# A change to a kernel

A Trainium2 kernel in raw Bass. Each change is traced through the code before it is run; then its result is given, and at the end why.

## The inputs

From the reference program:

~~~python
D_MODEL = 1024
BATCH = 1
SEQ = 256
DEPTH = 1
CHUNK = 64
Q_BLOCK = 128
A_HEADS = 8
A_HEAD_DIM = D_MODEL // 16
A_WIDTH = A_HEADS * A_HEAD_DIM
POOL_WINDOWS = (2, 4, 8, 16)
POOL_GROUPS = len(POOL_WINDOWS)
POOL_WIDTH = D_MODEL // 4
POOL_GROUP_DIM = POOL_WIDTH // POOL_GROUPS
CONV_WIDTH = D_MODEL // 4
CONV_K = 3
N_BRANCH = 3
MIX_WIDTH = A_WIDTH + POOL_WIDTH + CONV_WIDTH
D_FF = 4 * D_MODEL
RMS_EPS = 1e-6
NEG_INF = -1e30
IN_COLS = 3 * A_WIDTH + A_HEADS + POOL_WIDTH + 3 * CONV_WIDTH + N_BRANCH * D_MODEL
MIX_WIDTH_2 = D_MODEL
HEAD_DIM = 64
A_WIDTH_2 = D_MODEL // 4
B_WIDTH = D_MODEL // 2
C_WIDTH = D_MODEL // 4
A_HEADS_2 = A_WIDTH_2 // HEAD_DIM
B_HEADS = B_WIDTH // HEAD_DIM
C_GROUPS = C_WIDTH // HEAD_DIM
IN_COLS_2 = 2 * A_WIDTH_2 + 3 * B_WIDTH + 2 * C_WIDTH
CHUNK_2 = 128
MOBA_BLOCK = 256
MOBA_TOPK = 3
Q_BLK = 64
CONV_WIDTH_2 = 31
MEM_LEN = 256
X_HEADS = 4
X_HEAD_DIM = D_MODEL // X_HEADS
D_FF_2 = 4 * D_MODEL
EPS = 1e-6
def setup_inputs(seed=0):
    out = dict(first_inputs(seed))
    for name, value in second_inputs(seed + 1).items():
        if name != "x":
            out[name + "_2"] = value
    return out
def setup_inputs(seed=0):
    import zlib
    import numpy as np
    out = dict(_drawn_inputs(seed))
    spreads = {}
    factors = {'g_mix_post': 2.904,
     'g_ff_pre': 2.889,
     'g_ff_post': 3.222,
     'b_f': 64.0,
     'pool_scale': 2.904,
     'gate_ln_g_2': 14.076,
     'gate_ln_b_2': 35.165,
     'b_s_2': 25.903,
     'b_dw_2': 3.026,
     'conv_gn_b_2': 20.365,
     'conv_gn_g_2': 4.137,
     'post_ffn_g_2': 2.732}
    for name, (base, spread) in spreads.items():
        noise = np.random.default_rng([zlib.crc32(name.encode()), seed]).standard_normal(out[name].shape)
        drawn = base * np.exp(spread * noise) if base else spread * noise
        out[name] = __import__('jax').numpy.asarray(drawn.astype(out[name].dtype))
    for name, factor in factors.items():
        out[name] = (out[name] * factor).astype(out[name].dtype)
    return out
~~~

## The kernel

This version passes the check below. Parts that the changes do not touch are left out, as marked.

~~~python
from contextlib import ExitStack, contextmanager
import numpy as np
import concourse.bass as bass
import concourse.mybir as mybir
from concourse.alu_op_type import AluOpType as ALU
F32 = mybir.dt.float32
F32R = mybir.dt.float32r
ACT = mybir.ActivationFunctionType
AX = mybir.AxisListType
P = 128
D = 1024
S = 256
NT = S // P
KD = D // P
UK = 2
UN = 512
RING = 4
NEG = -1e30
EPS = 1e-6
NH, DH = 8, 64
XH, XD = 4, 256
WINDOWS = (2, 4, 8, 16)
TAPS3, TAPS31 = 3, 31
# ... lines 24 to 27 left out
COL_AT = dict(zip([n for n, _ in COLUMNS], np.cumsum([0] + [k for _, k in COLUMNS]).tolist()))
N_COLS = sum(k for _, k in COLUMNS)
G_MEM, G_MIX, B_ADA, G_FF, G_MIX2, G_X2, G_FF2 = (COL_AT[n] for n in (
    "mem_g_2", "g_mix_pre", "b_ada", "g_ff_pre", "pre_mix_g_2", "pre_x_g_2", "pre_ffn_g_2"))
W_DW, W_CONV, C_POOL, C_BDW, C_GNG, C_GNB = (COL_AT[n] for n in (
    "w_dw_2", "conv_w", "pool_scale", "b_dw_2", "conv_gn_g_2", "conv_gn_b_2"))
class Counter:
    def __init__(self, sem):
        self.sem, self.n, self.turn, self.per = sem, 0, None, 0
    def value(self):
        return self.n if self.turn is None else self.turn * self.per + self.n
def done(instruction, counter):
    instruction.then_inc(counter.sem, 1)
    counter.n += 1
    return (counter, counter.value())
def wait(engine, *marks):
    for counter, value in marks:
        engine.wait_ge(counter.sem, value)
@contextmanager
def loop(nc, turns, rates):
    starts = {c: c.n for c in rates}
    with nc.Fori(0, turns) as turn:
        for c, per in rates.items():
            c.turn, c.per = turn, per
        yield turn
        for c, per in rates.items():
            assert c.n - starts[c] == per, (c.n - starts[c], per)
    for c, per in rates.items():
        c.turn, c.n = None, starts[c] + per * turns
def as_f32(ap):
    return ap.bitcast(F32)
# ... lines 59 to 61 left out
def emit(nc, t, out, ctx):
# ... lines 63 to 73 left out
    h_f32 = sb("h_f32", [KD, S])
    h_hi = sb("h_hi", [KD, S], F32R)
    h_lo = sb("h_lo", [KD, S], F32R)
    br_hi = sb("branch_hi", [KD, S], F32R)
    br_lo = sb("branch_lo", [KD, S], F32R)
    mem_k = sb("mem_k", [KD, S])
    mem_v = sb("mem_v", [NT, D])
    gates = sb("gates", [3 * KD, S])
# ... lines 82 to 84 left out
    mix = sb("mix", [KD, S])
    soft = sb("softmax", [2, 384])
# ... lines 87 to 89 left out
    pad_u = sb("pad_u", [2, 30 + S])
    win_a = gates[:, 12:14].rearrange("p a s -> p (a s)")
    win_b = gates[:, 14:16].rearrange("p a s -> p (a s)")
    ident = sb("ident", [P])
# ... lines 94 to 98 left out
    cols = sb("vector_columns", [N_COLS])
    half = sb("minus_half", [2])
    adacol = sb("ada_cols", [32])
    silu_c = sb("silu_c", [KD])
    stat = sb("stat", [32])
# ... lines 104 to 118 left out
    bank = [ctx.enter_context(nc.psum_tensor(f"bank{b}", [P, UN], F32)) for b in range(8)]
# ... lines 120 to 123 left out
    used = ctx.enter_context(nc.semaphore("used"))
    ada_used = ctx.enter_context(nc.semaphore("ada_used"))
    PE, AC, VE, PO = counter("pe_done"), counter("act_done"), counter("dve_done"), counter("pool_done")
    def arrivals(name):
        c = counter(name)
        def start(engine, dst, src):
            engine.dma_start(dst, src).then_inc(c.sem, 16)
# ... lines 131 to 133 left out
    def AV(ins):
        return done(ins, VE)
    def AA(ins):
        return done(ins, AC)
    def then_v(ins):
        m = done(ins, VE)
        wait(dve, m)
        return m
# ... lines 142 to 156 left out
    def load_slabs(u0, slabs, w, c0=0, ada0=None):
# ... lines 158 to 170 left out
    def load_pairs(u0, pairs, w, ada0, c0=0):
# ... lines 172 to 208 left out
    FF_STEPS = 8
# ... lines 210 to 220 left out
    for c0 in (2048, 512, 1024, 0, 1536):
# ... lines 222 to 228 left out
    def then_p(ins):
        m = done(ins, PO)
        wait(pool, m)
        return m
# ... lines 233 to 238 left out
    def ada_op():
# ... lines 240 to 242 left out
        unit, k = a * RING + kc // UK, kc % UK
        acc = ada_acc[:, a % 4, :]
        if k == 0:
            dve.wait_ge(ada_in[unit % 2], 16 * (unit // 2 + 1))
        w = ada_raw[:, unit % 2, k, :]
        if kc == 0:
            if ada_sum["free"][a % 4]:
                wait(dve, ada_sum["free"][a % 4])
            ins = dve.tensor_scalar(acc, w, silu_c[:, 0:1], None, ALU.mult)
        else:
            wait(dve, ada_sum["last"])
            ins = dve.scalar_tensor_tensor(out=acc, in0=w, scalar=silu_c[:, kc:kc + 1], in1=acc,
                                           op0=ALU.mult, op1=ALU.add)
        ada_sum["last"] = AV(ins)
        if k == UK - 1:
            wait(dve, ada_sum["last"])
# ... lines 259 to 263 left out
    def split(u, slot):
        first = isinstance(u, int) and u < RING
        act.wait_ge(raw_in[slot], (u - slot) * (16 // RING) + 16)
        if not first:
            act.wait_ge(used, u - (RING - 1))
        act.copy(hi[:, slot], raw[:, slot]).then_inc(hi_done, 1)
        dve.wait_ge(hi_done, u + 1)
        dve.tensor_tensor(lo[:, slot], raw[:, slot], as_f32(hi[:, slot]), ALU.subtract).then_inc(lo_done, 1)
    def split_next():
        if split_at[0] < UNITS:
            split(split_at[0], split_at[0] % RING)
            n = split_at[0] // RING
# ... lines 276 to 284 stand in the diff
            wait(pe, *bank_free[b])
            bank_free[b] = []
    def three_passes(out_ap, a_hi, a_lo, b_hi, b_lo, start, stop, skip=False):
        pe.matmul(out_ap, a_hi, b_hi, start=start, stop=False, skip_group_check=skip)
        pe.matmul(out_ap, a_hi, b_lo, start=False, stop=False, skip_group_check=skip)
        return pe.matmul(out_ap, a_lo, b_hi, start=False, stop=stop, skip_group_check=skip)
    def unit_tokens(slot, k0, in_hi, in_lo, outs, first, last, cols=slice(0, UN), start_first=True):
        for k in range(UK):
            for tt in range(NT):
                tok = slice(tt * P, tt * P + P)
                mm = three_passes(outs[tt], in_hi[:, k0 + k, tok], in_lo[:, k0 + k, tok], hi[:, slot, k, cols],
                                  lo[:, slot, k, cols], first and k == 0 and (start_first or tt == 0),
                                  last and k == UK - 1, skip=True)
        return mm
    def unit_features(slot, k0, in_hi, in_lo, banks, first, last, tiles=4):
        for k in range(UK):
            for f in range(tiles):
                o = banks[f // 2][:, (f % 2) * S:(f % 2) * S + S]
                fc = slice(f * P, f * P + P)
                mm = three_passes(o, hi[:, slot, k, fc], lo[:, slot, k, fc], in_hi[:, k0 + k, :], in_lo[:, k0 + k, :],
# ... lines 305 to 320 left out
    def slab(kind, in_hi, in_lo, between=None, before=None, finish=None):
        b0 = 2 * parity[0]
        parity[0] ^= 1
        claim(b0, b0 + 1)
        for j in range(RING):
            if before:
                before(j)
            result = next_unit(kind, UK * j, in_hi, in_lo, [bank[b0], bank[b0 + 1]] if kind is unit_features
                      else [bank[b0][:, :], bank[b0 + 1][:, :]], first=(j == 0), last=(j == RING - 1),
                      finish=(lambda ps: finish(b0, ps)) if j == RING - 1 else None)
            if between:
                between(j)
        return result
    wait(act, cols_in)
    silu_ok = AA(act.activation(silu_c[:, :], cols[:, 0:KD], ACT.Silu))
    def rstd_of(sumsq, tmp, out_ap, n, ready):
        wait(pool, *ready)
        then_p(pool.tensor_scalar(tmp, sumsq, 1.0 / n, EPS, ALU.mult, ALU.add))
        return then_p(pool.tensor_tensor(out_ap, tmp, half[:, 0:out_ap.shape[1]], ALU.pow))
    NORM = gates[:, 0:8].rearrange("p a s -> p (a s)").rearrange("p (a d) -> p a d", a=NT)
    JUNK = gates[:, 20:24].rearrange("p a s -> p (a s)")
    def pre_norm(src, ready):
        normed = []
        for tt in range(NT):
            wait(act, *ready[tt])
            sq = AA(act.activation(JUNK, src[:, tt, :], ACT.Square, accum_out=stat[:, tt:tt + 1]))
            wait(act, sq)
            rs = rstd_of(stat[:, tt:tt + 1], stat[:, 2 + tt:3 + tt], stat[:, 4 + tt:5 + tt], D, [sq])
            wait(dve, *ready[tt], rs)
            normed.append(AV(dve.tensor_scalar(NORM[:, tt, :], src[:, tt, :], stat[:, 4 + tt:5 + tt], None, ALU.mult)))
# ... lines 351 to 368 stand in the diff
            for k in (2 * b, 2 * b + 1):
                m = AV(dve.scalar_tensor_tensor(out=dst_lo[:, k, :], in0=chunk_ps(k), scalar=gain[:, k:k + 1],
                                                in1=as_f32(dst_hi[:, k, :]), op0=ALU.mult, op1=ALU.subtract))
# ... lines 372 to 382 stand in the diff
            else:
                f32.append(AV(dve.tensor_scalar(h_f32[:, k, :], chunk_ps(k), gain[:, k:k + 1], shift[:, k:k + 1],
                                                ALU.mult, ALU.add)))
            bank_free[4 + k // 2] = [f32[k]]
        marks = [split_act(slice(k, k + 2), f32[k + 1]) for k in range(0, KD, 2)]
        return lambda k: marks[k // 2]
    def split_act(ks, ready, src=None, dst_hi=None, dst_lo=None):
        src = h_f32 if src is None else src
        dst_hi = h_hi if dst_hi is None else dst_hi
        dst_lo = h_lo if dst_lo is None else dst_lo
# ... lines 393 to 405 stand in the diff
        return buf[:, k:k + 2].rearrange("p a s -> p (a s)")
    wait(act, cols_in)
    wait(dve, cols_in)
    wait(pe, ident_ok)
    turned = turn(pre_norm(mem, mem_in))
    wait(dve, silu_ok)
    split_next()
    m_ready = gain_and_split(turned, cols[:, G_MEM:G_MEM + KD], br_hi, br_lo)
    for _ in range(RING - 1):
        split_next()
    then_p(pool.memset(ones[:, :], 1.0))
# ... lines 417 to 436 left out
    for g, w in enumerate(WINDOWS):
        s = 64 * (g % 2)
        then_p(pool.memset(rcount[s:s + 64, g // 2, 16:S], 1.0 / w))
        then_p(pool.tensor_scalar(cnt16[s:s + 64, g // 2, :], cnt16[s:s + 64, 2, :], float(w), None, ALU.min))
    pool_consts = then_p(pool.memset(pad_u[:, :, :], 0.0))
    wait(pool, small_in)
    wsT_ok = then_p(pool.affine_select(out=ws_T[:, :, :], in_=ws_T[:, :, :], compare_op=ALU.is_ge, fill=0.0, base=0,
                                       pattern=[[0, 4], [1, P]], channel_multiplier=-1))
    def wait_chunks(ready_of):
        return lambda j: wait(pe, ready_of(UK * j))
# ... lines 447 to 453 stand in the diff
            x_turned = turn(x_normed)
    wait(dve, pool_consts)
    rcount_ok = AV(dve.reciprocal(rcount[:, :, 0:16], cnt16[:, 0:2, :]))
    def ada_columns(slot, n_slabs, b, c0):
        for s in range(n_slabs):
            for j in range(4):
                mm = pe.matmul(bank[b][:, c0 + 4 * s + j:c0 + 4 * s + j + 1], ada_acc[:, slot + s, j * P:j * P + P],
                               ones[:, 0:1], start=True, stop=True, skip_group_check=True)
        return done(mm, PE)
    def load_row(dst, name, c0=0, group=None):
        return (group or arrivals(name + "_row_in"))(act, dst, t[name][0:1, c0:c0 + D].broadcast_to([P, D]))
    def ada_row(slot, dst, gain_in, b0):
        claim(b0, b0 + 1)
        for s in range(2):
            mm = pe.matmul(bank[b0 + s][:, :], ones[:, :], ada_acc[:, slot + s, :], start=True, stop=True)
        ps = done(mm, PE)
        wait(dve, ps, gain_in)
        for s in range(2):
            cs = slice(s * UN, s * UN + UN)
            added = AV(dve.tensor_tensor(dst[:, cs], dst[:, cs], bank[b0 + s][:, :], ALU.add))
            wait(dve, added)
            bank_free[b0 + s] = [added]
# ... lines 476 to 482 stand in the diff
        assert ada_sum["slab"] == 4
        wait(pe, ada_sum["ready"][3])
        b = 2 * parity[0]
        claim(b)
# ... lines 487 to 489 left out
        m = then_v(dve.tensor_tensor(adacol[:, 0:16], bank[b][:, 0:16], cols[:, B_ADA:B_ADA + 16], ALU.add))
        bank_free[b] = [m]
        m = then_v(dve.scalar_tensor_tensor(out=adacol[:, 8:16], in0=adacol[:, 8:16], scalar=1.0,
                                            in1=cols[:, G_MIX:G_MIX + KD], op0=ALU.add, op1=ALU.mult))
        wait(act, m)
# ... lines 495 to 501 stand in the diff
    k_ok = slab(unit_features, h_hi, h_lo,
         finish=evac_to(lambda i: pair(kT, 2 * i)))
    claim(4)
    wait(pe, small_in)
    for tt in range(NT):
        for k in range(KD):
            mm = pe.matmul(bank[4][:, tt * NH:tt * NH + NH], h_f32[:, k, tt * P:tt * P + P], w_fl[:, k, :],
                           start=(k == 0), stop=(k == KD - 1))
    fl_ps = done(mm, PE)
    wait(dve, fl_ps, small_in)
    for tt in range(NT):
# ... lines 513 to 526 left out
    v_ok = slab(unit_tokens, h_hi, h_lo,
         finish=evac_to(lambda i: v_tok[:, i, :]))
# ... lines 529 to 538 left out
    class HeadPair:
# ... lines 540 to 548 left out
        def scores(self, first_waits):
            g, soft = self.g, self.soft
            claim(*self.logit_banks)
            wait(pe, *first_waits)
            for e, tt, c0, c1 in self.parts():
                rows_ = slice(64 * e, 64 * e + 64)
                b = bank[self.logit_banks[e]]
                mm = pe.matmul(b[:, c0:c1], qT[rows_, g, tt * P:tt * P + P], kT[rows_, g, 0:c1 - c0],
                               start=True, stop=not self.forget)
                if self.forget:
                    head = 2 * g + e
                    mm = pe.matmul(b[:, c0:c1], nlogf8[:, 0, head:head + 1].to_broadcast([P, P]),
                                   upper[:, 0:c1 - c0], start=False, stop=(tt == 0))
                    if tt == 1:
                        mm = pe.matmul(b[:, c0 + P:c1], nlogf8[:, 1, head:head + 1].to_broadcast([P, P]),
                                       upper[:, 0:P], start=False, stop=True)
            ps = done(mm, PE)
            wait(dve, ps)
            for e, tt, c0, c1 in self.parts():
                dst, src_ps = soft[:, e, c0:c1], bank[self.logit_banks[e]][:, c0:c1]
                keys = slice(P, S) if tt == 0 else slice(0, S)
                if self.forget:
                    m = AV(dve.scalar_tensor_tensor(out=dst, in0=src_ps, scalar=cum8[:, tt, 2 * g + e:2 * g + e + 1],
                                                    in1=mask[:, keys], op0=ALU.add, op1=ALU.add))
                else:
                    slope = 2.0 ** (-8.0 * (2 * g + e + 1) / NH)
                    m = AV(dve.scalar_tensor_tensor(out=dst, in0=dist[:, keys], scalar=8.0 * slope, in1=src_ps,
                                                    op0=ALU.mult, op1=ALU.add))
                bank_free[self.logit_banks[e]] = [m]
            wait(dve, m)
            for e, tt, c0, c1 in self.parts():
# ... lines 580 to 587 stand in the diff
                                      scale=0.125, accum_out=self.rsum[:, i:i + 1]))
            self.exp_ok = m
        def normalize(self):
            wait(dve, self.exp_ok)
            m = AV(dve.reciprocal(self.rsum, self.rsum))
            wait(act, m)
            for e, tt, c0, c1 in self.parts():
                i = 2 * e + tt
                m = AA(act.activation(self.soft[:, e, c0:c1], self.soft[:, e, c0:c1], ACT.Copy,
                                      scale=self.rsum[:, i:i + 1]))
            self.prob_ok = m
        def turn(self):
            claim(*self.banks)
            wait(pe, self.prob_ok)
            for e in range(2):
                for c in range(0, 3 * P, P):
                    mm = pe.transpose(bank[self.banks[e]][:, c:c + P], self.soft[:, e, c:c + P], ident[:, :])
            ps = done(mm, PE)
            wait(act, ps)
            m0 = AA(act.copy(self.turned[:, 0, :], bank[self.banks[0]][:, 0:384]))
            wait(dve, ps)
            m1 = AV(dve.tensor_copy(self.turned[:, 1, :], bank[self.banks[1]][:, 0:384]))
            bank_free[self.banks[1]] = [m1]
            self.turned_ok = [m0, m1]
        def attend(self, v_ready):
            wait(pe, *self.turned_ok, *v_ready)
            for e in range(2):
                vc = slice((2 * self.g + e) * DH, (2 * self.g + e) * DH + DH)
                o = bank[self.banks[0]][64 * e:64 * e + 64]
                pT = self.turned[:, e, :]
                pe.matmul(o[:, 0:P], v_tok[:, 0, vc], pT[:, 0:P], start=True, stop=True)
                pe.matmul(o[:, P:S], v_tok[:, 0, vc], pT[:, P:S], start=True, stop=False)
                mm = pe.matmul(o[:, P:S], v_tok[:, 1, vc], pT[:, S:S + P], start=False, stop=True)
            self.branch_ok = to_branch(self.banks[0], slice(0, S), self.g, done(mm, PE))
    def to_branch(b, cols, tile, ps, scale=None, n=1):
# ... lines 623 to 645 left out
    pairs1 = [HeadPair(g, soft, probT_pair, True, (4, 5), (6, 7)) for g in range(4)]
    att1_waits = [*q_ok, *k_ok, cum_ok, upper_ok, mask_ok]
# ... lines 648 to 651 left out
    row_in = load_row(rowtmp[:, :], "g_mix_post", 0, mix_rows)
    gate_rows = []
    def make_gate_m_row(j):
        if j == 1:
            assert ada_sum["slab"] >= 6
# ... lines 657 to 664 stand in the diff
    PADW = 16
    for tile in range(2):
        then_p(pool.memset(win_a[:, 0:PADW], 0.0))
        then_p(pool.memset(win_b[:, 0:PADW], 0.0))
        then_p(pool.tensor_copy(pad_u[:, tile, PADW:PADW + S], mix[:, tile, :]))
        src = pad_u[:, tile, 0:PADW + S]
        bufs = (win_a, win_b)
        for step in range(2 * tile + 2):
            shift = 2 ** step
            last_step = step == 2 * tile + 1
            rows_ = slice(64, P) if last_step else slice(0, P)
            dst = bufs[step % 2]
# ... lines 677 to 686 left out
    wait(pool, *mixB_ok)
    conv_y = gates[:, 16:18]
    for tile in range(2):
        tap = gates[:, 12 + tile, :]
# ... lines 691 to 693 left out
        for k in range(TAPS3):
            wcol = cols[:, W_CONV + 2 * k + tile:W_CONV + 2 * k + tile + 1].to_broadcast([P, S])
            then_p(pool.tensor_tensor(tap if k else conv_y[:, tile, :], pad_u[:, tile, k:k + S], wcol, ALU.mult))
            if k:
                then_p(pool.tensor_tensor(conv_y[:, tile, :], conv_y[:, tile, :], tap, ALU.add))
        conv_ok = then_p(pool.tensor_tensor(conv_y[:, tile, :], conv_y[:, tile, :], mix[:, 4 + tile, :], ALU.mult))
    def gate_tiles(s):
        def take(b0, ps):
            wait(act, ps)
            if s == 3:
                wait(act, conv_br)
            for i in range(2):
                m = AA(act.activation(pair(gates, 4 * s + 2 * i), bank[b0 + i][:, :], ACT.Sigmoid))
# ... lines 707 to 724 stand in the diff
            claim(b)
            wait(pe, ada_sum["ready"][7])
            ps = ada_columns(2, 2, b, 0)
            ada_sum["free"][2:4] = [ps] * 2
            wait(dve, ps)
            m = AV(dve.tensor_tensor(adacol[:, 16:24], bank[b][:, 0:8], cols[:, B_ADA + 24:B_ADA + 32], ALU.add))
            bank_free[b] = [m]
        if s == 2:
            claim(7)
            wait(pe, pool_in, wpool_in, wp_zero)
            for tile in range(2):
                mm = pe.matmul(bank[7][:, tile * S:tile * S + S], wpool[:, tile, :], pooled[:, tile, :],
                               start=True, stop=True)
            ps = done(mm, PE)
            for tile in range(2):
                pool_ok = to_branch(7, slice(tile * S, tile * S + S), 4 + tile, ps,
                                    scale=cols[:, C_POOL + tile:C_POOL + tile + 1])
                wait(act, pool_ok)
            conv_br = split_to_branch(conv_y, 6, 2, conv_ok)
        if s == 3:
            wait(act, row0_ok)
            ff_rows = arrivals("ff_rows_in")
            load_row(rows[:, 1, :], "b_ada", 5 * D, ff_rows)
            row1_in = load_row(rowtmp[:, :], "g_ff_post", 0, ff_rows)
# ... lines 749 to 755 stand in the diff
                wait(pe, *([pr.branch_ok for pr in pairs1] if br == 0 else [pool_ok] if br == 1 else [conv_br]))
            for j in units:
                next_unit(unit_features, UK * j, br_hi, br_lo, [bank[b] for b in banks], first=(j == units[0]),
                          last=(j == units[-1]))
            ps = used_up_to(at[0])
            wait(dve, ps, gates_ok)
            for i, b in enumerate(banks):
                g = pair(gates, KD * br + 4 * n + 2 * i)
                if br == 0:
                    m = AV(dve.tensor_tensor(pair(h_f32, 4 * n + 2 * i), g, bank[b][:, :], ALU.mult))
                else:
                    m = AV(dve.tensor_tensor(g, g, bank[b][:, :], ALU.mult))
                bank_free[b] = [m]
# ... lines 769 to 780 stand in the diff
    wait(pe, ada_sum["ready"][9])
    ps = ada_columns(0, 2, 4, 0)
    wait(dve, ps)
    m = then_v(dve.tensor_tensor(adacol[:, 24:32], bank[4][:, 0:8], cols[:, B_ADA + 32:B_ADA + 40], ALU.add))
    bank_free[4] = [m]
    ffcols = then_v(dve.scalar_tensor_tensor(out=adacol[:, 24:32], in0=adacol[:, 24:32], scalar=1.0,
                                             in1=cols[:, G_FF:G_FF + KD], op0=ALU.add, op1=ALU.mult))
    def post_half(n, banks, ps, row, row_ok):
        wait(act, ps)
        wait(dve, row_ok)
        for tt in range(NT):
# ... lines 792 to 808 left out
    def out_projection(in_hi, in_lo, row, row_ok, before=None):
        for n in range(2):
            half_done = slab(unit_tokens, in_hi, in_lo, before=before if n == 0 else None,
                             finish=lambda b0, ps: post_half(n, (b0, b0 + 1), ps, row, row_ok))
        return post_sum(*half_done)
    x_ok = out_projection(h_hi, h_lo, rows[:, 0, :], row0_ok, before=lambda j: wait(pe, merged_ok[j]))
    def feed_forward(name, ready_of, row, row_ok):
        made = counter(name + "_made")
        first_used = at[0]
        hid = h_f32[:, 0:4]
        split_f = counter(name + "_relu")
        def w1_slab(u, before=None):
            for q in range(RING):
# ... lines 822 to 824 left out
                unit_features(q, UK * q, h_hi, h_lo, [bank[0], bank[1]], first=(q == 0),
                              last=(q == RING - 1)).then_inc(used, 1)
                split_ahead(u + q, q)
        def split_ahead(u, slot):
            if isinstance(u, int) and u + RING >= UNITS:
                return
            split(u + RING, slot)
            if isinstance(u, int):
                split_at[0] = u + RING + 1
        def take_hidden(j, u_end):
            act.wait_ge(used, u_end)
            if not (isinstance(j, int) and j == 0):
                act.wait_ge(made.sem, j)
            for i in range(2):
                act.activation(pair(hid, 2 * i), bank[i][:, :], ACT.Relu).then_inc(split_f.sem, 1)
            for i in range(2):
                dve.wait_ge(split_f.sem, j * 2 + (i + 1))
# ... lines 842 to 867 stand in the diff
        w1_slab(u, before=lambda q: wait(pe, ready_of(UK * q)))
# ... lines 869 to 892 stand in the diff
        return post_sum(*half_done[1])
    VE_PER_STEP = 6
    wait(act, ffcols)
    h_ready = affine_and_split(turn(pre_norm(x, x_ok)), adacol[:, 24:32], adacol[:, 16:24])
    row_post_mix = load_row(rows[:, 0, :], "post_mix_g_2")
    assert ada_sum["slab"] == A_SLABS
    wait(pe, ada_sum["ready"][A_SLABS - 1])
    _, row1_ok = ada_row(2, rows[:, 1, :], row1_in, 2)
# ... lines 901 to 905 left out
    def take_glu(b0, ps):
        sig = gates[:, 16:18]
        wait(act, ps)
        sig_ok = AA(act.activation(pair(gates, 16), bank[b0 + 1][:, :], ACT.Sigmoid))
        bank_free[b0 + 1] = [sig_ok]
        wait(dve, sig_ok, pad_zero)
        for tile in range(2):
            m = AV(dve.tensor_tensor(pad_u[:, tile, TAPS31 - 1:], bank[b0][:, tile * S:tile * S + S],
                                     sig[:, tile, :], ALU.mult))
        bank_free[b0] = [m]
        return m
# ... lines 917 to 922 stand in the diff
        def emit_tap():
            wait(dve, tap_marks[-1])
            if k == 0:
                ins = dve.tensor_scalar(conv_y[:, 0, :], pad_u[:, 0, 0:S], tap_column(0, 0), cols[:, C_BDW:C_BDW + 1],
                                        ALU.mult, ALU.add)
            else:
                ins = dve.scalar_tensor_tensor(out=conv_y[:, 0, :], in0=pad_u[:, 0, k:k + S], scalar=tap_column(k, 0),
                                               in1=conv_y[:, 0, :], op0=ALU.mult, op1=ALU.add)
            tap_marks.append(AV(ins))
        return emit_tap
# ... lines 933 to 943 stand in the diff
    wait(dve, dist_ok)
    def floats(a, b):
        return gates[:, a:b].rearrange("p a s -> p (a s)").rearrange("p (e c) -> p e c", e=2)
    pairs2 = [HeadPair(g, floats(3 * g, 3 * g + 3), probT_pair if g % 2 == 0 else floats(12, 15), False,
# ... lines 948 to 954 stand in the diff
        v_gelu = AA(act.activation(pair(mix, 2), bank[b0 + 1][:, :], ACT.Gelu))
        bank_free[b0], bank_free[b0 + 1] = [u_ok], [v_gelu]
        return u_ok, v_gelu
    def gate_norm():
        wait(dve, late["gelu"][1], small_in)
        for tt in range(NT):
# ... lines 961 to 972 stand in the diff
            then_v(dve.tensor_tensor(vg[:, tt, :], vg[:, tt, :], ln_rows[:, 0, :], ALU.mult))
            late["v"] = then_v(dve.tensor_tensor(vg[:, tt, :], vg[:, tt, :], ln_rows[:, 1, :], ALU.add))
    def gate_mix():
        b = 2 * parity[0]
        claim(b)
        wait(pe, late["v"], wsT_ok)
        for h in range(4):
            for tt in range(NT):
                c0 = (h // 2) * S + tt * P
                mm = pe.matmul(bank[b][64 * (h % 2):64 * (h % 2) + 64, c0:c0 + P], vg[:, tt, h * 64:h * 64 + 64],
                               ws_T[:, h, :], start=True, stop=True)
        ps = done(mm, PE)
        wait(dve, ps, late["gelu"][0])
        for tile in range(2):
            for tt in range(NT):
                c = slice(tt * P, tt * P + P)
                m = AV(dve.tensor_tensor(ya[:, tile, c], bank[b][:, tile * S + tt * P:tile * S + tt * P + P],
                                         bs_row[:, tile, :], ALU.add))
        bank_free[b] = [m]
        wait(dve, m)
        m = then_v(dve.tensor_tensor(ya, ya, u_T, ALU.mult))
        late["ya"] = split_to_branch(ya, 4, 2, m)
# ... lines 995 to 1001 stand in the diff
        wait(dve, ps, tap_marks[-1], conv1_ok)
        cen = then_v(dve.tensor_tensor(conv2, conv2, bank[NORM_BANK][:, :], ALU.subtract))
        wait(act, cen)
        late["squares"] = AA(act.activation(sq2, conv2, ACT.Square))
    def conv_norm():
        wait(pe, late["squares"])
        ps = done(pe.matmul(bank[NORM_BANK][:, :], blockmean[:, :], sq2, start=True, stop=True), PE)
# ... lines 1009 to 1018 stand in the diff
            m = AA(act.activation(conv_y[:, tile, :], conv_y[:, tile, :], ACT.Silu,
                                  bias=cols[:, C_GNB + tile:C_GNB + tile + 1],
                                  scale=cols[:, C_GNG + tile:C_GNG + tile + 1]))
        late["yc"] = split_to_branch(conv_y, 6, 2, m)
    p0, p1, p2, p3 = pairs2
    def start_pair(pr):
# ... lines 1025 to 1034 stand in the diff
    b0 = 2 * parity[0]
    parity[0] ^= 1
    claim(b0, b0 + 1)
    def unit_mixed(slot, k0, first, last):
        unit_features(slot, k0, h_hi, h_lo, [bank[b0]], first, last, tiles=2)
        return unit_tokens(slot, k0, h_hi, h_lo, [bank[b0 + 1][:, 0:S], bank[b0 + 1][:, S:2 * S]], first, last,
                           cols=slice(S, 2 * S), start_first=False)
    for j in range(RING):
        late["gelu"] = next_unit(unit_mixed, UK * j, first=(j == 0), last=(j == RING - 1),
                                 finish=(lambda ps: take_gelu(b0, ps)) if j == RING - 1 else None)
        follow(j)
    v_ok = slab(unit_tokens, h_hi, h_lo, between=lambda j: follow(RING + j), finish=evac_to(lambda i: v_tok[:, i, :]))
    tiles_of = {0: 4, 1: 0, 2: 2, 3: 6}
    claim(0, 1, 2, 3)
    for i, (n, k) in enumerate(OUT2_ORDER):
        if k == 0:
            wait(pe, late["ya"])
        elif k == 3:
            wait(pe, late["yc"])
        else:
            wait(pe, pairs2[2 * k - 2].branch_ok, pairs2[2 * k - 1].branch_ok)
        half_done = next_unit(unit_tokens, tiles_of[k], br_hi, br_lo, [bank[2 * n][:, :], bank[2 * n + 1][:, :]],
                              first=(k == 0), last=(k == 3), finish=(lambda ps: post_half(
# ... lines 1058 to 1065 left out
    mx, negmx, rsum = att[:, 0:2], att[:, 2:4], att[:, 4:6]
# ... lines 1067 to 1070 left out
        for tt in range(NT):
# ... lines 1072 to 1076 left out
        for tt in range(NT):
# ... lines 1078 to 1081 left out
        pr = xprob[h % 2]
        for tt in range(NT):
# ... lines 1084 to 1088 left out
        for tt in range(NT):
# ... lines 1090 to 1092 left out
        pr = xprob[h % 2]
# ... lines 1094 to 1112 left out
    xq_ok = [slab(unit_features, h_hi, h_lo, before=wait_chunks(h_ready), finish=evac_to(lambda i: pair(xq, 2 * i)))]
# ... lines 1114 to 1121 left out
    xq_ok.append(slab(unit_features, h_hi, h_lo, between=between, finish=evac_to(lambda i: pair(xq, 4 + 2 * i))))
# ... lines 1123 to 1127 left out
    x_ok = out_projection(br_hi, br_lo, rows[:, 1, :], row_post_x, before=lambda j: wait(pe, xp[f"o{j}"]))
# ... lines 1129 to 1131 left out
    for tt in range(NT):
# ... lines 1133 to 1160 left out
~~~

## The check

Each version is built for the chip and then run in the instruction-level simulator with its race detector on. The run must end, and the outputs must be finite and agree with the reference within bounds. A version can fail by a data race, a semaphore race, a deadlock, NaN or inf, wrong values, a read of memory that it has not written, or a refusal by the build. The simulator fills memory that was never written with NaN and refuses most reads of bytes that still belong to an earlier tile.

## Change 1, to the kernel above

~~~diff
--- before.py
+++ after.py
@@ -276,9 +276,10 @@
             for _ in range(2 if n < 4 or n in (5, 6) else 0 if n == 4 else 1):
                 ada_op()
             split_at[0] += 1
-            for _ in range(min(len(background), 3)):
-                background.pop(0)()
-    background = []
+            for queue, n in ((background, 3), (pool_background, 2)):
+                for _ in range(min(len(queue), n)):
+                    queue.pop(0)()
+    background, pool_background = [], []
     bank_free = [[] for _ in range(8)]
     def claim(*banks):
         for b in banks:
@@ -351,18 +352,21 @@
         return normed
     def turn(normed):
         claim(4, 5, 6, 7)
+        turned = []
         for tt in range(NT):
             wait(pe, normed[tt])
             for k in range(KD):
                 c0 = (k % 2) * S + tt * P
-                turned = pe.transpose(bank[4 + k // 2][:, c0:c0 + P], NORM[:, tt, k * P:k * P + P], ident[:, :])
-        return done(turned, PE)
+                mm = pe.transpose(bank[4 + k // 2][:, c0:c0 + P], NORM[:, tt, k * P:k * P + P], ident[:, :])
+                if tt == NT - 1 and k % 2:
+                    turned.append(done(mm, PE))
+        return turned
     def chunk_ps(k):
         return bank[4 + k // 2][:, (k % 2) * S:(k % 2) * S + S]
     def gain_and_split(turned, gain, dst_hi, dst_lo):
         marks = []
-        wait(act, turned)
         for b in range(KD // 2):
+            wait(act, turned[b])
             for k in (2 * b, 2 * b + 1):
                 m = AA(act.activation(dst_hi[:, k, :], chunk_ps(k), ACT.Copy, scale=gain[:, k:k + 1]))
             wait(dve, m)
@@ -372,11 +376,10 @@
             bank_free[4 + b] = [m]
             marks.append(m)
         return lambda k: marks[k // 2]
-    def affine_and_split(turned, gain, shift, hi_free=()):
-        wait(act, turned)
-        wait(dve, turned)
+    def affine_and_split(turned, gain, shift):
         f32 = []
         for k in range(KD):
+            wait(act if (k // 2) % 2 == 0 else dve, turned[k // 2])
             if (k // 2) % 2 == 0:
                 f32.append(AA(act.activation(h_f32[:, k, :], chunk_ps(k), ACT.Identity, bias=shift[:, k:k + 1],
                                              scale=gain[:, k:k + 1])))
@@ -393,13 +396,16 @@
         wait(dve, ready)
         then_v(dve.tensor_copy(dst_hi[:, ks, :], src[:, ks, :]))
         return AV(dve.tensor_tensor(dst_lo[:, ks, :], src[:, ks, :], as_f32(dst_hi[:, ks, :]), ALU.subtract))
-    def evac_to(dst):
-        return lambda b0, ready: evac_copy(b0, ready, dst)
-    def evac_copy(b0, ready, dst):
+    def evac_to(dst, scalar_only=False):
+        return lambda b0, ready: evac_copy(b0, ready, dst, scalar_only)
+    def evac_copy(b0, ready, dst, scalar_only=False):
         wait(act, ready)
         m0 = AA(act.copy(dst(0), bank[b0][:, :]))
-        wait(dve, ready)
-        m1 = AV(dve.tensor_copy(dst(1), bank[b0 + 1][:, :]))
+        if scalar_only:
+            m1 = AA(act.copy(dst(1), bank[b0 + 1][:, :]))
+        else:
+            wait(dve, ready)
+            m1 = AV(dve.tensor_copy(dst(1), bank[b0 + 1][:, :]))
         bank_free[b0], bank_free[b0 + 1] = [m0], [m1]
         return [m0, m1]
     def pair(buf, k):
@@ -447,7 +453,7 @@
     x_normed = None
     for n in range(2):
         slab(unit_features, br_hi, br_lo, before=wait_chunks(m_ready) if n == 0 else None,
-             finish=evac_to(lambda i: pair(mem_k, 4 * n + 2 * i)))
+             finish=evac_to(lambda i: pair(mem_k, 4 * n + 2 * i), scalar_only=True))
         if n == 0:
             x_normed = pre_norm(x, [[x_in], [x_in]])
         else:
@@ -476,7 +482,7 @@
             m = AV(dve.tensor_tensor(dst[:, cs], dst[:, cs], rowtmp[:, cs], ALU.mult))
         return ps, m
     slab(unit_tokens, br_hi, br_lo,
-         finish=evac_to(lambda i: mem_v[:, i, 0:UN]))
+         finish=evac_to(lambda i: mem_v[:, i, 0:UN], scalar_only=True))
     def mixer_columns(j):
         if j != 1:
             return
@@ -495,7 +501,7 @@
         mixer_input.append(affine_and_split(x_turned, adacol[:, 8:16], adacol[:, 0:8]))
     mixer_input = []
     slab(unit_tokens, br_hi, br_lo, between=mixer_columns,
-         finish=evac_to(lambda i: mem_v[:, i, UN:2 * UN]))
+         finish=evac_to(lambda i: mem_v[:, i, UN:2 * UN], scalar_only=True))
     h_ready = mixer_input[0]
     q_ok = slab(unit_features, h_hi, h_lo, before=wait_chunks(h_ready),
          finish=evac_to(lambda i: pair(qT, 2 * i)))
@@ -580,8 +586,9 @@
                 i = 2 * e + tt
                 m = AV(dve.tensor_reduce(self.mx[:, i:i + 1], soft[:, e, c0:c1], AX.X, ALU.max))
             wait(dve, m)
-            m = AV(dve.tensor_scalar(self.negmx, self.mx, -0.125, None, ALU.mult))
-            wait(act, m)
+            self.max_ok = AV(dve.tensor_scalar(self.negmx, self.mx, -0.125, None, ALU.mult))
+        def exponentials(self):
+            wait(act, self.max_ok)
             for e, tt, c0, c1 in self.parts():
                 i = 2 * e + tt
                 m = AA(act.activation(soft[:, e, c0:c1], soft[:, e, c0:c1], ACT.Exp, bias=self.negmx[:, i:i + 1],
@@ -657,8 +664,23 @@
             wait(pe, ada_sum["ready"][5])
             gate_rows.append(ada_row(0, gate_m_row, row_in, 2 * parity[0]))
             ada_sum["free"][0:2] = [gate_rows[0][0]] * 2
+    def attention1(unit):
+        g, stage = unit // 6, unit % 6
+        if g >= 4:
+            return
+        pr = pairs1[g]
+        if stage == 0:
+            pr.scores(att1_waits)
+        if stage == 1:
+            pr.exponentials()
+        if stage == 2:
+            pr.normalize()
+        if stage == 4:
+            pr.turn()
+        if stage == 5:
+            pr.attend(v_ok)
     mixA_ok = slab(unit_features, h_hi, h_lo, between=make_gate_m_row, finish=evac_to(lambda i: pair(mix, 2 * i)))
-    mixB_ok = slab(unit_features, h_hi, h_lo, finish=evac_to(lambda i: pair(mix, 4 + 2 * i)))
+    mixB_ok = slab(unit_features, h_hi, h_lo, between=attention1, finish=evac_to(lambda i: pair(mix, 4 + 2 * i)))
     _, row0_ok = gate_rows[0]
     wait(pool, *mixA_ok, rcount_ok)
     pooled = gates[:, 18:20]
@@ -707,18 +729,8 @@
                 bank_free[b0 + i] = [m]
             return m
         return take
-    def attention1(unit):
-        pr, stage = pairs1[unit // 6], unit % 6
-        if stage == 0:
-            pr.scores(att1_waits)
-        if stage == 2:
-            pr.normalize()
-        if stage == 3:
-            pr.turn()
-        if stage == 4:
-            pr.attend(v_ok)
     for s in range(6):
-        gates_ok = slab(unit_features, h_hi, h_lo, between=lambda j: attention1(4 * s + j), finish=gate_tiles(s))
+        gates_ok = slab(unit_features, h_hi, h_lo, between=lambda j: attention1(RING + 4 * s + j), finish=gate_tiles(s))
         if s == 1:
             assert ada_sum["slab"] >= 8
             b = 2 * parity[0]
@@ -749,7 +761,7 @@
     merged_ok = []
     for n in range(2):
         sets = ((0, 1), (2, 3), (4, 5)) if n == 0 else ((6, 7), (0, 1), (2, 3))
-        got = []
+        got, added = [], [None, None]
         for br, (units, banks) in enumerate(zip(((0, 1), (2,), (3,)), sets)):
             claim(*banks)
             if n == 0:
@@ -769,12 +781,16 @@
                 got.append(m)
             if br:
                 for i in range(2):
-                    wait(dve, got[-1])
+                    wait(pool, got[len(got) - 2 + i])
                     acc = pair(h_f32, 4 * n + 2 * i)
-                    m = AV(dve.tensor_tensor(acc, acc, pair(gates, KD * br + 4 * n + 2 * i), ALU.add))
-                    got.append(m)
+                    added[i] = then_p(pool.tensor_tensor(acc, acc, pair(gates, KD * br + 4 * n + 2 * i), ALU.add))
         for i in range(2):
-            merged_ok.append(split_act(slice(4 * n + 2 * i, 4 * n + 2 * i + 2), got[-1]))
+            k = 4 * n + 2 * i
+            wait(act, added[i])
+            m = AA(act.copy(pair(h_hi, k), pair(h_f32, k)))
+            wait(dve, m)
+            merged_ok.append(AV(dve.tensor_tensor(pair(h_lo, k), pair(h_f32, k), as_f32(pair(h_hi, k)),
+                                                  ALU.subtract)))
     parity[0] = 0
     assert ada_sum["slab"] >= 10
     claim(4)
@@ -842,26 +858,27 @@
                 r = pair(hid, 2 * i)
                 m = AV(dve.tensor_tensor(r, r, r, ALU.mult))
             wait(dve, m)
-        def split_hidden(w2_end):
+        def split_hidden(w2_end, tile0=0):
             for i in range(2):
                 f = slice(2 * i, 2 * i + 2)
+                to = slice(tile0 + 2 * i, tile0 + 2 * i + 2)
                 if i == 0 and w2_end is not None:
                     dve.wait_ge(used, w2_end)
-                then_v(dve.tensor_copy(br_hi[:, f, :], hid[:, f, :]))
-                ins = dve.tensor_tensor(br_lo[:, f, :], hid[:, f, :], as_f32(br_hi[:, f, :]), ALU.subtract)
+                then_v(dve.tensor_copy(br_hi[:, to, :], hid[:, f, :]))
+                ins = dve.tensor_tensor(br_lo[:, to, :], hid[:, f, :], as_f32(br_hi[:, to, :]), ALU.subtract)
                 m = AV(ins)
             wait(dve, m)
             dve.sem_inc(made.sem, 1)
-        def w2_step(j, u, first, last, after=None):
+        def w2_step(j, u, first, last, after=None, tile0=0):
             pe.wait_ge(made.sem, j + 1)
             for q in range(RING):
                 pe.wait_ge(lo_done, u + (q + 1))
                 n = q // 2
-                unit_tokens(q, UK * (q % 2), br_hi, br_lo, [bank[4 + 2 * n][:, :], bank[5 + 2 * n][:, :]],
+                unit_tokens(q, tile0 + UK * (q % 2), br_hi, br_lo, [bank[4 + 2 * n][:, :], bank[5 + 2 * n][:, :]],
                             first=first and q % 2 == 0, last=last and q % 2 == 1).then_inc(used, 1)
-                split_ahead(u + q, q)
                 if after:
                     after(q)
+                split_ahead(u + q, q)
         u = at[0]
         assert u % RING == 0
         claim(0, 1, 4, 5, 6, 7)
@@ -869,24 +886,30 @@
         take_hidden(0, u + RING)
         split_hidden(None)
         u += RING
-        def step(i, u, first):
+        LAST_TILE = 4
+        def step(i, u, first, final=False):
             pe.wait_ge(split_f.sem, i * 2 + 2)
             w1_slab(u)
             take_hidden(i + 1, u + RING)
-            w2_step(i, u + RING, first, False)
-            split_hidden(u + 2 * RING)
+            if not final:
+                w2_step(i, u + RING, first, False)
+            split_hidden(None if final else u + 2 * RING, tile0=LAST_TILE if final else 0)
+            if final:
+                w2_step(i, u + RING, first, False)
         step(0, u, True)
         u += 2 * RING
-        with loop(nc, FF_STEPS - 2, {VE: VE_PER_STEP}) as i:
+        with loop(nc, FF_STEPS - 3, {VE: VE_PER_STEP}) as i:
             step(i + 1, i * (2 * RING) + u, False)
-        u += (FF_STEPS - 2) * 2 * RING
+        u += (FF_STEPS - 3) * 2 * RING
+        step(FF_STEPS - 2, u, False, final=True)
+        u += 2 * RING
         split_at[0] = u + RING
         half_done = []
         def after(q):
             if q % 2:
                 n = q // 2
                 half_done.append(post_half(n, (4 + 2 * n, 5 + 2 * n), used_up_to(u + q + 1), row, row_ok))
-        w2_step(FF_STEPS - 1, u, False, True, after)
+        w2_step(FF_STEPS - 1, u, False, True, after, tile0=LAST_TILE)
         at[0] = u + RING
         bank_free[0] = bank_free[1] = [(split_f, 2 * FF_STEPS)]
         parity[0] = 0
@@ -917,6 +940,7 @@
     glu_ok = slab(unit_features, h_hi, h_lo, before=wait_chunks(h_ready), finish=take_glu)
     conv_y = mix[:, 4:6]
     tap_marks = [glu_ok]
+    late = {}
     def tap_column(k, tile):
         return cols[:, W_DW + 2 * k + tile:W_DW + 2 * k + tile + 1]
     def vector_tap(k):
@@ -933,11 +957,14 @@
     background.extend(vector_tap(k) for k in range(TAPS31))
     wait(pool, glu_ok)
     tap = gates[:, 15, :]
-    for k in range(TAPS31):
-        dst = tap if k else conv_y[:, 1, :]
-        then_p(pool.tensor_tensor(dst, pad_u[:, 1, k:k + S], tap_column(k, 1).to_broadcast([P, S]), ALU.mult))
-        other = tap if k else cols[:, C_BDW + 1:C_BDW + 2].to_broadcast([P, S])
-        conv1_ok = then_p(pool.tensor_tensor(conv_y[:, 1, :], conv_y[:, 1, :], other, ALU.add))
+    def pool_tap(k):
+        def emit_tap():
+            dst = tap if k else conv_y[:, 1, :]
+            then_p(pool.tensor_tensor(dst, pad_u[:, 1, k:k + S], tap_column(k, 1).to_broadcast([P, S]), ALU.mult))
+            other = tap if k else cols[:, C_BDW + 1:C_BDW + 2].to_broadcast([P, S])
+            late["conv1"] = then_p(pool.tensor_tensor(conv_y[:, 1, :], conv_y[:, 1, :], other, ALU.add))
+        return emit_tap
+    pool_background.extend(pool_tap(k) for k in range(TAPS31))
     q_ok = slab(unit_features, h_hi, h_lo, finish=evac_to(lambda i: pair(qT, 2 * i)))
     k_ok = slab(unit_features, h_hi, h_lo, finish=evac_to(lambda i: pair(kT, 2 * i)))
     att2_waits = [*q_ok, *k_ok]
@@ -948,7 +975,6 @@
                        *[(4, 5) if g % 2 == 0 else (6, 7)] * 2) for g in range(4)]
     ya = gates[:, 18:20]
     u_T, vg = mix[:, 0:2], mix[:, 2:4]
-    late = {}
     def take_gelu(b0, ps):
         wait(act, ps)
         u_ok = AA(act.activation(pair(mix, 0), bank[b0][:, :], ACT.Gelu))
@@ -961,12 +987,9 @@
             then_v(dve.bn_stats(stats6[:, tt, :], vg[:, tt, :]))
             m = then_v(dve.bn_aggr(stat[:, 2 * tt:2 * tt + 2], stats6[:, tt, :]))
         var = stat[:, 0:4].rearrange("p (a b) -> p a b", b=2)[:, :, 1]
-        late["var"] = AV(dve.tensor_scalar(stat[:, 4:6], var, EPS, None, ALU.add))
-        wait(act, late["var"])
-        late["std"] = AA(act.activation(stat[:, 6:8], stat[:, 4:6], ACT.Sqrt))
+        late["rstd"] = rstd_of(var, stat[:, 4:6], stat[:, 6:8], 1, [m])
     def gate_scale():
-        wait(dve, late["std"])
-        then_v(dve.reciprocal(stat[:, 6:8], stat[:, 6:8]))
+        wait(dve, late["rstd"])
         for tt in range(NT):
             then_v(dve.tensor_scalar(vg[:, tt, :], vg[:, tt, :], stat[:, 2 * tt:2 * tt + 1], stat[:, 6 + tt:7 + tt],
                                      ALU.subtract, ALU.mult))
@@ -995,7 +1018,8 @@
     conv2, sq2 = pair(mix, 4), pair(mix, 6)
     NORM_BANK = 4
     def conv_center():
-        assert not background
+        assert not background and not pool_background
+        conv1_ok = late["conv1"]
         claim(NORM_BANK)
         wait(pe, tap_marks[-1], conv1_ok, pool_consts)
         ps = done(pe.matmul(bank[NORM_BANK][:, :], blockmean[:, :], conv2, start=True, stop=True), PE)
@@ -1009,10 +1033,9 @@
         wait(dve, ps)
         m = AV(dve.tensor_scalar(sq2, bank[NORM_BANK][:, :], EPS, None, ALU.add))
         bank_free[NORM_BANK] = [m]
-        wait(act, m)
-        m = AA(act.activation(sq2, sq2, ACT.Sqrt))
+        wait(pool, m)
+        m = then_p(pool.tensor_tensor(sq2, sq2, half[:, 0:1].to_broadcast([P, 2 * S]), ALU.pow))
         wait(dve, m)
-        then_v(dve.reciprocal(sq2, sq2))
         m = then_v(dve.tensor_tensor(conv2, conv2, sq2, ALU.mult))
         wait(act, m)
         for tile in range(2):
@@ -1025,10 +1048,11 @@
         return lambda: pr.scores(att2_waits)
     def finish_pair(pr):
         return lambda: pr.attend(v_ok)
-    plan = {0: [start_pair(p0)], 1: [start_pair(p1)], 2: [p0.normalize], 3: [gate_norm, start_pair(p2), p1.normalize],
-            4: [gate_scale], 5: [start_pair(p3), gate_mix, p2.normalize], 6: [p0.turn], 7: [p1.turn, p3.normalize],
-            8: [finish_pair(p0), finish_pair(p1)], 9: [p2.turn, p3.turn], 10: [finish_pair(p2), finish_pair(p3)],
-            12: [conv_center], 13: [conv_norm]}
+    plan = {0: [start_pair(p0)], 1: [p0.exponentials, start_pair(p1)], 2: [p1.exponentials, p0.normalize],
+            3: [gate_norm, start_pair(p2), p1.normalize],
+            4: [p2.exponentials, gate_scale], 5: [start_pair(p3), p2.normalize], 6: [p3.exponentials, gate_mix, p0.turn],
+            7: [p1.turn, p3.normalize], 8: [finish_pair(p0), finish_pair(p1)], 9: [p2.turn, p3.turn],
+            10: [finish_pair(p2), finish_pair(p3)], 11: [conv_center], 12: [conv_norm]}
     def follow(unit):
         for step in plan.get(unit, ()):
             step()
~~~

### Trace

1. Hunks in order.
- `split_next` drains a second queue, `pool_background`, two per unit.
- `turn` returns one mark per bank 4..7. `gain_and_split` and `affine_and_split` wait per bank.
- `evac_to` gains `scalar_only`, used for mem_k and mem_v.
- `HeadPair.scores` ends after `negmx`. A new method `exponentials` holds the Exp loop.
- `attention1` moves forward and starts in the mixB slab.
- The merge adds move to Pool, and the merged split is done by ACT then DVE.
- The feed-forward loop shrinks to 5 turns. A `final` step writes br tiles 4..7.
- The 31 Pool taps become queued closures. `late` moves up.
- Gate and conv norms use Pool `pow`, and the second plan is rearranged.

2. Queue. `n` is rebound by the `for queue, n` loop, but its earlier use (`range(2 if n < 4 ...`) comes first. Pool taps: 31 at two per unit need 16 units. The q, k, mixed and v slabs after the `extend` supply 16, and `conv_center` is at follow unit 11, past unit 7. `late["conv1"]` is therefore set there, provided `next_unit` calls `split_next` (that line is left out). `background` needs 11 units.

3. `turn`. The mark for bank 4+b is taken at tt=1 and odd k, the bank's last transpose. The tt=0 writes precede it on PE, and matmuls complete in program order per the Trainium skill's TensorE page. In `affine_and_split`, bank 4 goes to ACT, 5 to DVE, 6 to ACT, 7 to DVE, each with its own wait. `split_act` waits for `f32[k+1]`, produced by the same engine as `f32[k]`. This closes.

4. `scalar_only`. Both copies are on ACT after `wait(act, ready)`, and both banks get AC marks in `bank_free`. It is legal, since ScalarE reads PSUM.

5. Attention 1 in mixB. The slab uses banks 0..3 and the pairs use 4..7. Units run 0..27. Pair 3 attends at unit 23, and units 24..27 return at `g >= 4`. The `claim(7)` after s=2 falls after unit 15 (g=2, stage 3), between pair 1's attend and pair 2's turn at unit 16, and the `claim(7)` and the turns each claim bank 7 with its marks. It closes.

6. Merge. `got[len(got) - 2 + i]` is the mark of product i of the current branch. It is a later VE value than the br=0 product, so both Pool inputs are complete. `then_p` makes the br=2 add wait for the br=1 add. ACT waits for `added[i]` and DVE waits for ACT. All operands are SBUF, so Pool is legal. It closes.

7. Feed-forward. Step 0, then 5 turns (i+1 = 1..5), then `step(6, final)`, then `w2_step(7)`. In the final step the order is w1, `take_hidden(7)`, `split_hidden` into tiles 4..7, then `w2_step(6)` reading tiles 0..3. `take_hidden(7)` waits made >= 7, which `split_hidden` of step 5 supplies. `w2_step(6)` also waits for 7. `w2_step(7)` waits for 8 and reads with `tile0=4`. VE marks per turn: 2 in `take_hidden` plus 4 in `split_hidden` equals 6. No cycle and no overlap appears.

8. `exponentials`. Which buffer does `soft` name there? `scores` opens with `g, soft = self.g, self.soft`, a local of that method. The new method opens with only `wait(act, self.max_ok)` and then runs
`act.activation(soft[:, e, c0:c1], soft[:, e, c0:c1], ACT.Exp, bias=self.negmx[:, i:i + 1], ...)`.
No local binding exists, so the name resolves to the enclosing `soft = sb("softmax", [2, 384])` in `emit`. The build raises no name error.

9. First layer. `pairs1` are built as `HeadPair(g, soft, probT_pair, True, ...)`, so `self.soft` is that same buffer and the exponentials are correct there.

10. Second layer. `pairs2` are built as `HeadPair(g, floats(3 * g, 3 * g + 3), ...)`, so their logits lie in `gates`. `p0.exponentials` at unit 1 reads the old "softmax" buffer, left initialised by pairs1[3]. It writes exp there and sums it into `rsum`. `normalize` then scales `self.soft[:, e, c0:c1]`, which is gates tiles 0..2, still raw logits. `turn` and `attend` feed raw logits divided by an unrelated sum into the value product. The same holds for p1, p2 and p3.

11. Is this a race or an unwritten read? The stale buffer was written. ACT owns its Exp writes in order, and earlier PE reads of it are long waited for. Logits written by DVE are covered for ACT by `max_ok`. So neither.

12. Magnitude. For the non-forget case the logits are `dist * 8 * slope + ps`, with no separate mask operand, so masked keys must come from `dist` itself. Its fill is in left-out lines; `NEG = -1e30` is the constant at hand, and it makes a masked logit about -4e30 (head 0) to -3e28 (head 7). Correct code turns those into 0 through Exp. Here they survive. A row sum of 128 or 256 values near exp(-max/8) is of order 1e2, so the "probabilities" are of order -1e28 and attention outputs reach 1e28 to 1e30.

13. Consequence. These go to br_hi and br_lo and through the output projection. The post norm needs a sum of squares: (1e28)^2 is 1e56, above the fp32 limit of 3.4e38, so inf turns up in the square or its accumulator. If the later rstd becomes 0, the output might be finite but wrong. The body of `post_half` is left out, but an RMS norm squares these values.

14. Remaining places. `rstd_of(var, ..., 1, [m])` uses half[:, 0:2], and `half` has 2 columns. The pow over `sq2` broadcasts `half[:, 0:1]` in SBUF, and DVE waits for the Pool mark. `gate_mix` at unit 6 follows `gate_scale` at 4. These close.

15. Weighing. The one fault is the unbound `soft` in `exponentials`. It is certain on every schedule and reached in the second attention. The unexponentiated mask values should overflow when squared, so non-finite values are forecast first. Plain wrong values are the alternative if `dist` carries a milder fill or the inf is swallowed.

Verdict before the run: it produces NaN or inf (chance of passing: 3 in 100).

### Result

The version failed with a data race.

~~~text
RaceCondition: Single-core race (core 0)
READ(softmax) without proper synchronization with prior op WRITE(softmax) which is Activation instruction #311, but this READ is only synchronized with Activation instructions through #310.
Prior Instruction I-5763 : ACT Activation wait:S[dve_done]>=339 out=[dt.float32@softmax_set:[[768, 128], [1, 128]], dt.float32@softmax_stats_set+8:[[48, 128], [1, 1]]] in=[dt.float32@softmax_set:[[768, 128], [1, 128]], dt.float32@softmax_stats_set+4:[[48, 128], [1, 1]], 0.125, 0] func=ActivationFunctionType.Exp  update:S[act_done]++1
Current Instruction I-5830 : ACT Activation wait:S[dve_done]>=351 out=[dt.float32@softmax_set:[[768, 128], [1, 128]], dt.float32@softmax_stats_set+20:[[48, 128], [1, 1]]] in=[dt.float32@softmax_set:[[768, 128], [1, 128]], dt.float32@softmax_stats_set+16:[[48, 128], [1, 1]], 0.125, 0] func=ActivationFunctionType.Exp  update:S[act_done]++1
~~~

## Trying a fix

Steps 8 and 10 found it. Both messages' Exps use softmax columns from 0: stats+4 and +8 are likely p0's, +16 and +20 p1's. Act #311 is the prior write, known only through #310. `exponentials` needs its own `soft = self.soft`.

~~~diff
--- before.py
+++ after.py
@@ -589,4 +589,5 @@
             self.max_ok = AV(dve.tensor_scalar(self.negmx, self.mx, -0.125, None, ALU.mult))
         def exponentials(self):
+            soft = self.soft
             wait(act, self.max_ok)
             for e, tt, c0, c1 in self.parts():
~~~

Each pair now exponentiates the buffer its own `scores` wrote, and `max_ok` follows those DVE writes. In the second attention the four pairs occupy separate gates tiles, so the shared softmax buffer is no longer touched. The first attention is unchanged. The binding adds no instruction, count or space. The remaining risk is a second fault hidden behind this stop, in the rearranged plan, the final feed-forward step or the Pool norms, whose printed waits appear to close. Chance of passing: 80 in 100.

The patched version passed the check.

The run confirms that binding `soft` to the pair's own buffer removes the reported race and that the patched version passes the check; it was not run on a chip. The patch cures the fault and gives up nothing of the change: the split into `scores` and `exponentials` and the rearranged plan stay. It shows no other place to mend, and the run tested no other hunk alone.

## Why change 1 failed

The rule that decides the case comes from the message: a read needs synchronization with the completed write, even on the same engine. Here `max_ok` orders p1's Exp after its own logits, not after p0's Exp.

Before the change, the Exp loop stood in `scores`, under `g, soft = self.g, self.soft`, so each second-layer pair worked in its own `gates` tiles. In the first layer the pairs do share one buffer, but `normalize`, `turn` and the next `scores` supply the chain through PE and DVE.

A chip would be harmed: by the code, raw logits reach `turn`, scaled by sums from another buffer. Whether this ACT read would itself be stale, with at least three Exps between, is not settled (not run).

The trace in hindsight. Steps 8 to 10 found the wrong buffer and its effect. Step 11 went wrong: "ACT owns its Exp writes in order … So neither." It took queue order for completion and considered only `max_ok`, the logits' mark. The Trainium skill's VectorE page warns that a same-engine read-after-write needs a semaphore and reports a stale case for a ScalarE accumulator output too.

The plan shows the pair: `1: [p0.exponentials, start_pair(p1)]`, `2: [p1.exponentials, p0.normalize]`. No ACT mark of p0 is awaited before p1, so the race is found before any output is compared.

Step 12 supposed that `dist` holds `NEG` fill, though its lines are left out, and steps 13 and 15 built the overflow forecast on that. Whether non-finite values would follow is not run.

To carry over. When a method is split, check which outer variable each lost local now resolves to. If objects come to share a buffer that way, follow its in-place operations across them for a completion wait, same engine included, before estimating values.
